# Gate projection, first-product phase: PE, DVE and Activation all in hand order, operand builds cut into steps, one more result held on chip

A Trainium2 kernel in Tile, reviewed for correctness before it was run.

## The reference

~~~python
import jax, jax.numpy as jnp
from jax import lax
import numpy as np
D_MODEL = 1024
BATCH = 1
SEQ = 1024
DEPTH = 1
EPS = 1e-6
POOL_WINDOWS = (2, 4, 8, 16)
N_POOL_GROUPS = len(POOL_WINDOWS)
POOL_WIDTH = D_MODEL // 2
POOL_GC = POOL_WIDTH // N_POOL_GROUPS
HEAD_DIM = 64
N_Q_HEADS = (D_MODEL // 2) // HEAD_DIM
N_KV_HEADS = 2
GROUP = N_Q_HEADS // N_KV_HEADS
ATTN_WIDTH = N_Q_HEADS * HEAD_DIM
KV_WIDTH = N_KV_HEADS * HEAD_DIM
WINDOW = 128
BLOCK = 128
NEG_INF = -1e30
ROPE_THETA = 500000.0
ROT_DIM = HEAD_DIM // 4
N_BRANCHES = 2
GATE_WIDTH = N_BRANCHES * D_MODEL
IN_SPLITS = (POOL_WIDTH, POOL_WIDTH + ATTN_WIDTH, POOL_WIDTH + ATTN_WIDTH + KV_WIDTH,
             POOL_WIDTH + ATTN_WIDTH + 2 * KV_WIDTH)
IN_WIDTH = POOL_WIDTH + ATTN_WIDTH + 2 * KV_WIDTH + GATE_WIDTH
D_FF = 4 * D_MODEL
kernel_name = "hybrid_pool_swa_sink_gated_block"
def _rmsnorm(x, g):
    xf = x.astype(jnp.float32)
    r = lax.rsqrt(jnp.mean(xf * xf, axis=-1, keepdims=True) + EPS)
    return (xf * r * g.astype(jnp.float32)).astype(x.dtype)
def _partial_rotary(t, cos, sin):
    half = ROT_DIM // 2
    t1 = t[..., :half]
    t2 = t[..., half:ROT_DIM]
    c = cos[None, :, None, :].astype(t.dtype)
    s = sin[None, :, None, :].astype(t.dtype)
    return jnp.concatenate([t1 * c - t2 * s, t2 * c + t1 * s, t[..., ROT_DIM:]], axis=-1)
def _multiscale_pool(u, w_pool, pool_scale):
    B, S, _ = u.shape
    uf = u.astype(jnp.float32)
    cs = jnp.pad(jnp.cumsum(uf, axis=1), ((0, 0), (1, 0), (0, 0)))
    t = jnp.arange(S)
    pooled = []
    for gi, w in enumerate(POOL_WINDOWS):
        c = cs[..., gi * POOL_GC:(gi + 1) * POOL_GC]
        upper = c[:, 1:]
        lower = jnp.pad(c[:, :S + 1 - w], ((0, 0), (w - 1, 0), (0, 0)))
        count = jnp.minimum(t + 1, w).astype(jnp.float32)[None, :, None]
        pooled.append((upper - lower) / count)
    pooled = jnp.stack(pooled, axis=2)
    diff = (pooled - uf.reshape(B, S, N_POOL_GROUPS, POOL_GC)).astype(u.dtype)
    mixed = jnp.einsum('bsgc,gcd->bsgd', diff, w_pool)
    return mixed.reshape(B, S, POOL_WIDTH) * pool_scale
def _sliding_window_sink_attention(q, k, v, sinks):
    B, S = q.shape[0], q.shape[1]
    nb = S // BLOCK
    qb = q.reshape(B, nb, BLOCK, N_KV_HEADS, GROUP, HEAD_DIM)
    def with_prev(t):
        tb = t.reshape(B, nb, BLOCK, N_KV_HEADS, HEAD_DIM)
        prev = jnp.pad(tb[:, :-1], ((0, 0), (1, 0), (0, 0), (0, 0), (0, 0)))
        return jnp.concatenate([prev, tb], axis=2)
    kk = with_prev(k)
    vv = with_prev(v)
    scale = HEAD_DIM ** -0.5
    s = jnp.einsum('bnqhgd,bnkhd->bnhgqk', qb, kk).astype(jnp.float32) * scale
    qi = jnp.arange(BLOCK)[:, None]
    kj = jnp.arange(2 * BLOCK)[None, :]
    rel = qi + BLOCK - kj
    band = (rel >= 0) & (rel < WINDOW)
    has_prev = (jnp.arange(nb) > 0)[:, None, None] | (kj >= BLOCK)[None]
    valid = band[None] & has_prev
    s = jnp.where(valid[None, :, None, None], s, NEG_INF)
    sink = jnp.broadcast_to(sinks.astype(jnp.float32).reshape(1, 1, N_KV_HEADS, GROUP, 1, 1),
                            s.shape[:-1] + (1,))
    p = jax.nn.softmax(jnp.concatenate([s, sink], axis=-1), axis=-1)[..., :-1]
    o = jnp.einsum('bnhgqk,bnkhd->bnqhgd', p.astype(v.dtype), vv)
    return o.reshape(B, S, ATTN_WIDTH)
def setup_inputs(seed: int = 0) -> dict:
    key = jax.random.key(seed)
    ks = jax.random.split(key, 16)
    nrm = jax.random.normal
    f32 = jnp.float32
    def gain(k):
        return 1.0 + 0.1 * nrm(k, (DEPTH, D_MODEL), f32)
    return {
        "x": nrm(ks[0], (BATCH, SEQ, D_MODEL), f32),
        "g_mix_pre": gain(ks[1]),
        "w_in": nrm(ks[2], (DEPTH, D_MODEL, IN_WIDTH), f32) * D_MODEL ** -0.5,
        "b_in": 0.02 * nrm(ks[3], (DEPTH, IN_WIDTH), f32),
        "w_pool": nrm(ks[4], (DEPTH, N_POOL_GROUPS, POOL_GC, POOL_GC), f32) * POOL_GC ** -0.5,
        "pool_scale": 1.0 + 0.1 * nrm(ks[5], (DEPTH, POOL_WIDTH), f32),
        "attn_sinks": 0.5 * nrm(ks[6], (DEPTH, N_Q_HEADS), f32),
        "w_branch_pool": nrm(ks[7], (DEPTH, POOL_WIDTH, D_MODEL), f32) * POOL_WIDTH ** -0.5,
        "w_branch_attn": nrm(ks[8], (DEPTH, ATTN_WIDTH, D_MODEL), f32) * ATTN_WIDTH ** -0.5,
        "w_out": nrm(ks[9], (DEPTH, D_MODEL, D_MODEL), f32) * D_MODEL ** -0.5,
        "g_mix_post": gain(ks[10]),
        "g_mlp_pre": gain(ks[11]),
        "w_up": nrm(ks[12], (DEPTH, D_MODEL, D_FF), f32) * D_MODEL ** -0.5,
        "w_down": nrm(ks[13], (DEPTH, D_FF, D_MODEL), f32) * D_FF ** -0.5,
        "g_mlp_post": gain(ks[14]),
    }
def reference(x, g_mix_pre, w_in, b_in, w_pool, pool_scale, attn_sinks, w_branch_pool,
              w_branch_attn, w_out, g_mix_post, g_mlp_pre, w_up, w_down, g_mlp_post):
    B, S, _ = x.shape
    pos = jnp.arange(S, dtype=jnp.float32)
    inv_freq = ROPE_THETA ** (-jnp.arange(0, ROT_DIM, 2, dtype=jnp.float32) / ROT_DIM)
    ang = pos[:, None] * inv_freq[None, :]
    cos, sin = jnp.cos(ang), jnp.sin(ang)
    for l in range(DEPTH):
        h = _rmsnorm(x, g_mix_pre[l])
        proj = jnp.einsum('bsd,de->bse', h, w_in[l]) + b_in[l]
        u_pool, q, k, v, gates = jnp.split(proj, IN_SPLITS, axis=-1)
        y_pool = _multiscale_pool(u_pool, w_pool[l], pool_scale[l])
        q = _partial_rotary(q.reshape(B, S, N_Q_HEADS, HEAD_DIM), cos, sin)
        k = _partial_rotary(k.reshape(B, S, N_KV_HEADS, HEAD_DIM), cos, sin)
        v = v.reshape(B, S, N_KV_HEADS, HEAD_DIM)
        y_attn = _sliding_window_sink_attention(
            q.reshape(B, S, N_KV_HEADS, GROUP, HEAD_DIM), k, v, attn_sinks[l])
        g = jax.nn.sigmoid(gates.astype(jnp.float32)).astype(x.dtype)
        g_pool, g_attn = g[..., :D_MODEL], g[..., D_MODEL:]
        merged = (g_pool * jnp.einsum('bsc,cd->bsd', y_pool, w_branch_pool[l])
                  + g_attn * jnp.einsum('bsc,cd->bsd', y_attn, w_branch_attn[l]))
        mix = jnp.einsum('bsd,de->bse', merged, w_out[l])
        x = x + _rmsnorm(mix, g_mix_post[l])
        h2 = _rmsnorm(x, g_mlp_pre[l])
        ff = jnp.einsum('bsf,fd->bsd',
                        jnp.square(jax.nn.relu(jnp.einsum('bsd,df->bsf', h2, w_up[l]))), w_down[l])
        x = x + _rmsnorm(ff, g_mlp_post[l])
    return x
_drawn_inputs = setup_inputs
def setup_inputs(seed=0):
    import zlib
    import numpy as np
    out = dict(_drawn_inputs(seed))
    spreads = {}
    factors = {'b_in': 3.3, 'attn_sinks': 8.0}
    for name, (base, spread) in spreads.items():
        noise = np.random.default_rng([zlib.crc32(name.encode()), seed]).standard_normal(out[name].shape)
        drawn = base * np.exp(spread * noise) if base else spread * noise
        out[name] = __import__('jax').numpy.asarray(drawn.astype(out[name].dtype))
    for name, factor in factors.items():
        out[name] = (out[name] * factor).astype(out[name].dtype)
    return out
~~~

## The kernel before

This version passed the check below.

Parts that the change does not touch are left out, as marked.

~~~python
import numpy as np
from contextlib import ExitStack
import concourse.bass as bass
import concourse.tile as tile
from concourse import mybir
from concourse._compat import with_exitstack
F32 = mybir.dt.float32
F32R = mybir.dt.float32r
AF = mybir.ActivationFunctionType
ALU = mybir.AluOpType
AX = mybir.AxisListType
P = 128
S = 1024
D = 1024
NT = S // P
NK = D // P
EPS = 1e-6
NEG = -1e30
WINDOWS = (2, 4, 8, 16)
NH = 8
HD = 64
ROT = 16
THETA = 500000.0
F = 4096
NF = F // P
HEAD_ORDER = (0, 4, 1, 5, 2, 6, 3, 7)
PASSES = ((0, 0), (0, 1), (1, 0))
C_ID = 0
C_MASK = C_ID + P
C_COS = C_MASK + 2 * P
C_SIN = C_COS + NT * 8
C_CNT = C_SIN + NT * 8
C_N = C_CNT + 16
V_G = 0
V_BU = V_G + 8
V_BG = V_BU + 4
V_PS = V_BG + 16
V_ONE = V_PS + 4
V_N = V_ONE + 1
@with_exitstack
def block_kernel(ctx: ExitStack, tc, xt, x, consts, vecs, sinks, b_qkv, g_post, g_mlp, g_mlp_post,
# ... lines 42 to 44 left out
    cp = ctx.enter_context(tc.tile_pool(name="cp", bufs=1))
    bcp = ctx.enter_context(tc.tile_pool(name="bcp", bufs=2))
    st = ctx.enter_context(tc.tile_pool(name="st", bufs=3))
    wp = ctx.enter_context(tc.tile_pool(name="wp", bufs=6))
    sp = ctx.enter_context(tc.tile_pool(name="sp", bufs=3))
    psa_pool = tc.tile_pool(name="psa", bufs=1, space=bass.MemoryType.PSUM)
# ... lines 51 to 56 left out
    def stage(shape):
        return st.tile([P] + shape, F32, tag="st", name=nm("st"))
    def wslot(shape):
        return wp.tile([P] + shape, F32R, tag="wh", name=nm("wh"))
    yp_pool = tc.tile_pool(name="yy", bufs=4, side="right")
    yy = yp_pool.__enter__()
    ga_ = ctx.enter_context(tc.tile_pool(name="ga", bufs=6))
    ap_pool = tc.tile_pool(name="ap", bufs=1)
    ap_ = ap_pool.__enter__()
    def at(tag, bufs, shape, dt=F32):
        return ap_.tile([P] + shape, dt, tag=tag, name=nm(tag), bufs=bufs)
    def bank(tag, shape=None):
        return psum["pool"].tile([P] + (shape or [512]), F32, tag=tag, name=nm(tag), bufs=psum["bufs"][tag])
    def small(n=8, tag="sm"):
        return sp.tile([P, n], F32, tag=tag, name=nm(tag))
    def flat(t):
        return t.rearrange("p a b -> p (a b)")
    def f32(ap):
        return ap.bitcast(F32)
    def split(hi, lo, src, eng=dve, first=None):
        if first is None:
            act.copy(hi, src)
        else:
            first.tensor_copy(hi, src)
        eng.tensor_tensor(lo, src, f32(hi), ALU.subtract)
    def rsqrt(out_r, sums, n):
# ... lines 83 to 96 left out
    ROOT_D = D ** -0.5
# ... lines 98 to 116 left out
    cst = cp.tile([P, C_N], F32, name="cst")
    vec = cp.tile([P, V_N], F32, name="vec")
    snk = cp.tile([P, NH], F32, name="snk")
    nsnk = cp.tile([P, NH], F32, name="nsnk")
    r1 = cp.tile([P, NT], F32, name="r1")
    eps = cp.tile([P, 1], F32, name="eps")
    dve.memset(eps, EPS)
    pad = sp.tile([P, 32], F32, name="pad", bufs=1)
# ... lines 125 to 127 left out
    ident = cst[:, C_ID:C_ID + P]
    from_prev = cst[:, C_MASK:C_MASK + P].bitcast(mybir.dt.uint32)
    own_t = cst[:, C_MASK + P:C_MASK + 2 * P]
    neg = pad[:, :1]
    def bcast(src, n):
        t = bcp.tile([P, 1024], F32, tag="bc", name=nm("bc"))
        nc.sync.dma_start(t[:, :n], src.unsqueeze(0).broadcast_to([P, n]))
        return t
    xpool = tc.tile_pool(name="xp", bufs=16, side="right", reuse_waits="tile")
    xp = xpool.__enter__()
    xs_ = []
    wq, wkv = [], []
    nc.sync.dma_start(vec, vecs)
    def mm_q(n, k, bq):
        for j, (xh, h) in enumerate(PASSES):
            pe.matmul(bq, xs_[k][n // 4][:, xh, n % 4 * P:(n % 4 + 1) * P], wq[k][:, h, :],
                      start=k == 0 and j == 0, stop=k == NK - 1 and j == 2)
    def bkv_of(n):
        return bkv[n // 2 * 2][:, n % 2, :] if n < 4 else bkv[n][:, 0, :]
    def mm_kv(n, k, joint=False):
        for j, (xh, h) in enumerate(PASSES):
            pe.matmul(bkv_of(n), xs_[k][n // 4][:, xh, n % 4 * P:(n % 4 + 1) * P],
                      wkv[k // 2][:, h, k % 2, :], start=k == 0 and j == 0 and not (joint and n % 2),
                      stop=k == NK - 1 and j == 2 and not (joint and n % 2 == 0))
    bq01 = bank("sc", [2, 512])
    bq = {0: bq01[:, 0, :], 1: bq01[:, 1, :], 2: bank("mm"), 3: bank("mm")}
    bkv = {0: bank("at", [2, 256]), 2: bank("at", [2, 256])}
    bss = bank("at", [NT])
    sq = at("qkv", 3, [S])
    ones = vec[:, V_ONE:V_ONE + 1]
    for k in range(NK):
# ... lines 159 to 167 left out
        halves_ = [xp.tile([P, 2, 512], F32R, tag="x", name=nm("x")) for _ in range(2)]
        gk = vec[:, V_G + k:V_G + k + 1]
        q = wslot([2, 512]) if k < 6 else ga_.tile([P, 2, 512], F32R, tag="ga", name=nm("wq"))
        if k % 2 == 0:
            wkv.append(ga_.tile([P, 2, 2, 256], F32R, tag="ga", name=nm("wkv")))
# ... lines 173 to 182 left out
        else:
            act.activation(xs, xs, AF.Square)
            (pool if k < NK - 1 else dve).tensor_tensor(sq, sq, xs, ALU.add)
        xs_.append(halves_)
        wq.append(q)
# ... lines 188 to 203 left out
    for th in range(2):
        for kh in range(2):
            y[th][kh] = yy.tile([P, 2, 512], F32, tag="y", name=nm("y"))
    qts = {}
    tfs = {}
    def pre_qkv(n):
# ... lines 210 to 219 left out
        b = sp.tile([P, 10, 2, 8], F32, tag="rb", name=nm("rb"), bufs=1)
# ... lines 221 to 231 left out
    def post_qkv(n):
        tf = tfs.pop(n)
        t = tf[:, :768].rearrange("p (h d) -> p h d", d=HD)
        if n:
            bt, bk = bank("at"), bank("at")
        else:
            b = bank("sc", [2, 512])
            bt, bk = b[:, 0], b[:, 1]
        for m in range(4):
# ... lines 241 to 256 left out
    SCALE = HD ** -0.5
    def wide(ap):
        return ap.unsqueeze(1).unsqueeze(1).broadcast_to([P, 2, 2, P])
    def score(n, g):
# ... lines 261 to 265 left out
        s4 = scores[n][:, :, 2 * g:2 * g + 2, :]
        sb = bank("sc", [2, 2, 256])
        for i in range(2):
            m = 2 * g + i
# ... lines 270 to 280 left out
    def softmax_max(n):
        s8 = scores[n].rearrange("p a b k -> p (a b) k")
        nmx, es, den = (sp.tile([P, NH], F32, tag=t, name=nm(t)) for t in ("nmx", "es", "den"))
# ... lines 284 to 299 left out
    def attend_t(n):
        s8 = scores.pop(n)
        pt = [at("s4", 4, [NH, P], F32R) for _ in range(2)]
        for kv in range(2):
            b = bank("at", [4, P])
            for m in range(4):
                pe.transpose(b[:, m], s8[:, kv, m], ident)
# ... lines 307 to 315 left out
    def attend_v(n):
        pt, pc = probs.pop(n)
        yb = bank("at", [4, P])
        mms = [(v, p, kv, j) for v, p in (((vs[n - 1], pt), (dvs[n], pc)) if n else ((vs[0], pt),))
               for j in ((0, 0), (1, 0), (0, 1)) for kv in range(2)]
# ... lines 321 to 326 left out
    rb = bcp.tile([P, 1024], F32, tag="bc", name="rb_all")
    def make_rb():
        for th in range(2):
            b = bank("mm")
            for i in range(4):
                n = 4 * th + i
# ... lines 333 to 340 left out
    def mm_fm(bs, whi, wlo, rhs, nk):
        for k in range(nk):
# ... lines 343 to 345 left out
            for th in range(2):
                pe.matmul(bs[th], wlo[:, k, :], rhs(k, 0, th), start=False, stop=k == nk - 1)
    def xr(k, hl, th):
        return xs_[k][th][:, hl, :]
    OPERAND = {1: "B11", 2: "B21", 3: "B22", 4: "T4", 5: "T1", 6: "T2", 7: "T3"}
    class Pairs:
        def __init__(self, src, big, result, close_first, close0, close1):
# ... lines 353 to 355 left out
            self.raw, self.w, self.sums, self.f0, self.b1 = {}, {}, {}, {}, {}
        def load(self, f, t=None):
            t = stage([NK, P]) if t is None else t
            nc.sync.dma_start(t, self.src[f])
            self.raw[f] = t
        def operand(self, p, i):
            r0, r1_ = self.raw[2 * p], self.raw.get(2 * p + 1)
            if i in (5, 6, 3):
                if p not in self.sums:
                    self.sums[p] = ga_.tile([P, 2, 4, P], F32, tag="ga", name=nm("ws"))
                    dve.tensor_tensor(self.sums[p][:, 0], r1_[:, :4], r1_[:, 4:], ALU.add)
                src, s2 = self.sums[p][:, 0], self.sums[p][:, 1]
                if i == 6:
                    dve.tensor_tensor(s2, src, r0[:, :4], ALU.subtract)
                    src = s2
                elif i == 3:
                    src = r0[:, 4:]
                    dve.tensor_tensor(src, src, s2, ALU.subtract)
            elif i == 7:
                src = r0[:, :4]
                dve.tensor_tensor(src, r0[:, :4], r1_[:, :4], ALU.subtract)
# ... lines 377 to 380 left out
            self.w[p, i] = t
        def prepare(self, p):
            self.load(2 * p)
            self.operand(p, 1)
            self.operand(p, 2)
        def mm(self, b, p, i, kts=range(4), after=False):
            w, xo = self.w[p, i], self.X[OPERAND[i]]
            for kt in kts:
                for j, (wh, xh) in enumerate(PASSES):
                    pe.matmul(b, w[:, wh, kt, :], xo[kt][:, xh, :], start=not after and kt == 0 and j == 0,
                              stop=kt == 3 and j == 2, skip_group_check=after)
        def m1(self, p, b, f=None):
            self.b1[p] = b
            self.mm(b, p, 1)
# ... lines 395 to 432 left out
    def ar(shape):
        return ga_.tile([P] + shape, F32R, tag="ga", name=nm("ar"))
    def load_u(gi):
        ws = stage([NK, P])
        nc.sync.dma_start(ws, w_u[gi])
        def parts():
            wu[gi] = wslot([NK, P]), wslot([NK, P])
            split(*wu[gi], ws)
        between[1].append(parts)
# ... lines 442 to 450 left out
    def u_half(gi, th):
        if th == 0:
            ut[gi] = ga_.tile([P, S], F32, tag="ga", name=nm("u"))
        (whi, wlo), u = wu[gi], ut[gi]
        sl = slice(th * 512, (th + 1) * 512)
        b = bank("mm")
        mms = [(k, xh, 0) for k in range(NK) for xh in range(2)] + [(k, 0, 1) for k in range(NK)]
        for j, (k, xh, h) in enumerate(mms):
            pe.matmul(b, (whi, wlo)[h][:, k, :], xr(k, xh, th), start=j == 0, stop=j == len(mms) - 1)
            if j == 7:
                flush(between[th])
            if j % 2:
                yield 2 * 0.227
        dve.tensor_tensor(u[:, sl], b, rb[:, sl], ALU.mult)
        if th == 1 and gi < 2:
            nc.sync.dma_start(u_dram[gi], u)
        elif th == 1:
            us[gi] = u
    def wb_half(gi, dj):
        if dj == 0:
            wt[gi] = ga_.tile([P, D], F32, tag="ga", name=nm("wt"))
        (whi, wlo), t = wb[gi], wt[gi]
        sl = slice(dj * 512, (dj + 1) * 512)
        b = bank("mm")
        for j, (ph, w) in enumerate(((0, whi), (1, whi), (0, wlo))):
            pe.matmul(b, wpts[0][:, ph, gi, :], w[:, sl], start=j == 0, stop=j == 2)
        yield 3 * 0.227
        def out():
            act.copy(t[:, sl], b)
# ... lines 480 to 484 left out
    def others():
        for n in range(4, NT):
            flush(late)
            bq[n] = bank("mm")
            for k in range(NK):
                mm_q(n, k, bq[n])
                yield 3 * 0.227
            if n == NT - 1:
                load_u(3)
                flush(between[1])
            bkv[n] = bank("at" if n == 4 else "mm", [1, 256])
            for k in range(NK):
                mm_kv(n, k)
                yield 3 * 0.12
            if n == 4:
                late.append(lambda: pre_qkv(4))
            else:
                pre_qkv(n)
        wps = stage([4, P])
        nc.sync.dma_start(wps, w_pool)
        between[0].append(lambda: split(wpt[:, 0], wpt[:, 1], wps))
        wpt = bcp.tile([P, 2, 4, P], F32R, tag="bc", name="wpt")
        wpts.append(wpt)
        for gi in (3, 2, 1, 0):
            load_wb(gi)
            if gi:
                load_u(gi - 1)
            yield from u_half(gi, 0)
            if gi < 3:
                yield from wb_half(gi + 1, 1)
            yield from u_half(gi, 1)
            yield from wb_half(gi, 0)
        yield from wb_half(0, 1)
    stream = others()
    owed = [0.0]
    def fill(t):
        owed[0] += t
        while owed[0] > 0:
            c = next(stream, None)
            if c is None:
                owed[0] = 0.0
                return
            owed[0] -= c
    def pool_in(gi, u, place):
        w = WINDOWS[gi]
        act.activation(u, u, AF.Identity, bias=vec[:, V_BU + gi:V_BU + gi + 1])
        src, step = u, 1
        while step < w:
            t = place()
            dve.tensor_tensor(t[:, step:], src[:, step:], src[:, :S - step], ALU.add)
            dve.tensor_copy(t[:, :step], src[:, :step])
            src, step = t, 2 * step
            yield
        dve.scalar_tensor_tensor(u[:, w - 1:], src[:, w - 1:], 1.0 / w, u[:, w - 1:], ALU.mult, ALU.subtract)
        dve.tensor_tensor(src[:, :w - 1], src[:, :w - 1], cst[:, C_CNT:C_CNT + w - 1], ALU.mult)
        dve.tensor_tensor(u[:, :w - 1], src[:, :w - 1], u[:, :w - 1], ALU.subtract)
        yield
    def y_place():
        return flat(yy.tile([P, 2, 512], F32, tag="y", name=nm("t")))
    def gate_first(f, b):
        dve.tensor_tensor(f, b, rb[:, :512], ALU.mult)
    def gate_close(m, f):
        act.activation(f, f, AF.Sigmoid, bias=vec[:, V_BG + m:V_BG + m + 1])
        nc.scalar.dma_start(z_dram[m], f)
    def gate_close0(m, f):
        dve.tensor_tensor(f[:, 512:], f[:, 512:], rb[:, 512:], ALU.mult)
        gate_close(m, f)
    def gate_close1(m, f):
        dve.tensor_tensor(f, f, rb, ALU.mult)
        gate_close(m, f)
    def gate_result():
        return flat(yy.tile([P, 2, 512], F32, tag="y", name=nm("z")))
    gt = Pairs(w_g, ar, gate_result, gate_first, gate_close0, gate_close1)
    raw_x = {}
    def load_x(kt, place):
        for k in (kt, 4 + kt):
            t = place()
            nc.sync.dma_start(t, xt[k])
            raw_x.setdefault(kt, []).append(t)
    def build_gate(kt, place):
        ab = raw_x.pop(kt)
        act.activation(ab[0], ab[0], AF.Identity, scale=vec[:, V_G + kt:V_G + kt + 1])
        gb = vec[:, V_G + 4 + kt:V_G + 5 + kt]
        a0, a1, b0, b1 = (t[:, th * 512:(th + 1) * 512] for t in ab for th in range(2))
        dve.tensor_tensor(a0, a1, a0, ALU.subtract)
        dve.scalar_tensor_tensor(a1, b1, gb, a1, ALU.mult, ALU.subtract)
        dve.scalar_tensor_tensor(b1, b1, gb, a0, ALU.mult, ALU.subtract)
        dve.scalar_tensor_tensor(b0, b0, gb, b1, ALU.mult, ALU.subtract)
        for name, src in (("T2", b1), ("T1", a0), ("T3", a1), ("T4", b0)):
            t = place()
            split(t[:, 0, :], t[:, 1, :], src)
            gt.X[name][kt] = t
    for kt in range(4):
        for n, (k, th) in (("B11", (kt, 0)), ("B21", (4 + kt, 0)), ("B22", (4 + kt, 1))):
            gt.X[n][kt] = xs_[k][th]
    LOW, HIGH = range(4), range(4, 8)
    with tc.manual_schedule(engines={mybir.EngineType.PE, mybir.EngineType.DVE, mybir.EngineType.Activation}):
        pre_qkv(0)
        pre_qkv(1)
        fill(5.4)
        post_qkv(0)
        pre_qkv(2)
        fill(2.8)
        score(0, 0)
        score_prev(0, 0)
        pre_qkv(3)
        score(0, 1)
        score_prev(0, 1)
        post_qkv(1)
        softmax_max(0)
        make_rb()
        softmax_exp(0, range(3))
        fill(3.0)
        score(1, 0)
        score_prev(1, 0)
        softmax_exp(0, range(3, 8))
        post_qkv(2)
        fill(0.7)
        score(1, 1)
        softmax_scale(0)
        score_prev(1, 1)
        softmax_max(1)
        fill(3.7)
        sums = {}
        def pump(k, gi):
            if gi not in sums:
                sums[gi] = pool_in(gi, us[gi], y_place)
            for _ in range(k):
                next(sums[gi])
        for n in range(NT):
            attend_t(n)
            if n == 0:
                softmax_exp(1, LOW)
            if n + 2 < NT:
                score(n + 2, 0)
            if n + 1 < NT:
                softmax_exp(n + 1, HIGH)
            if n + 2 < NT:
                score_prev(n + 2, 0)
            attend_own(n)
            if n + 1 < NT:
                softmax_scale(n + 1)
            flush(late)
            if n in (4, 5):
                pump(1, 3)
            elif n == 6:
                pump(1, 2)
            fill(3.8)
            if n + 2 < NT:
                score(n + 2, 1)
                score_prev(n + 2, 1)
                softmax_max(n + 2)
            if n + 3 < NT:
                post_qkv(n + 3)
            if n + 2 < NT:
                softmax_exp(n + 2, LOW)
            if n == 4:
                pump(1, 3)
            elif n == 5:
                pump(2, 3)
                nc.sync.dma_start(u_dram[3], us.pop(3))
            elif n == 6:
                pump(2, 2)
                load_x(0, lambda: at("qkv", 3, [S]))
            elif n == 7:
                pump(1, 2)
                nc.sync.dma_start(u_dram[2], us.pop(2))
                gt.prepare(0)
            fill(3.0 if n == NT - 1 else 4.4)
            attend_v(n)
            if n % 4 == 3:
                for kh in range(2):
                    nc.sync.dma_start(y_dram[n // 4 * 2 + kh], flat(y[n // 4][kh]))
        gt.prepare(1)
        fill(1e3)
        flush(between[0])
        flush(between[1])
        gt.prepare(2)
        build_gate(0, lambda: xp.tile([P, 2, 512], F32R, tag="x", name=nm("T")))
    ap_pool.__exit__(None, None, None)
    psa_pool.__exit__(None, None, None)
    psum["pool"] = ctx.enter_context(tc.tile_pool(name="ps", bufs=4, space=bass.MemoryType.PSUM,
                                                reuse_waits="tile"))
    psum["bufs"] = {"at": 4, "mm": 4}
    gp_pool = tc.tile_pool(name="gp", bufs=17, reuse_waits="tile")
    gp = gp_pool.__enter__()
    def g32(shape):
        return gp.tile([P] + shape, F32, tag="g", name=nm("g"))
    def gr(shape):
        return gp.tile([P] + shape, F32R, tag="g", name=nm("gr"))
    NG0, NHELD = 8, 5
    def first(p):
        gt.m1(p, bank("mm"), g32([S]) if 2 <= p < NHELD else None)
    def second(p):
        gt.m2(p)
        if p >= NHELD:
            nc.scalar.dma_start(z_dram[2 * p], gt.f0.pop(p))
    with tc.manual_schedule(engines={mybir.EngineType.PE}):
        first(0)
        first(1)
        first(2)
        second(0)
        gt.prepare(3)
        load_x(1, lambda: g32([S]))
        build_gate(1, lambda: gr([2, 512]))
        first(3)
        second(1)
        gt.prepare(4)
        first(4)
        second(2)
        gt.prepare(5)
        load_x(2, lambda: g32([S]))
        build_gate(2, lambda: gr([2, 512]))
        first(5)
        second(3)
        gt.prepare(6)
        first(6)
        second(4)
        load_x(3, lambda: ga_.tile([P, S], F32, tag="ga", name=nm("xr")))
        build_gate(3, lambda: gr([2, 512]))
        gt.prepare(7)
        first(7)
        second(5)
        second(6)
        second(7)
    asp = [[None, None], [None, None]]
    def load_attn():
        for kh in range(2):
            for th in range(2):
                ws = stage([2, 512])
                nc.sync.dma_start(flat(ws), y_dram[2 * th + kh])
                hi = xp.tile([P, 2, 512], F32R, tag="x", name=nm("yahi"))
                lo = xp.tile([P, 2, 512], F32R, tag="x", name=nm("yalo"))
                split(hi, lo, ws)
                asp[th][kh] = (hi, lo)
    for p in range(8):
        if NHELD <= p + 1 < 8:
            gt.f0[p + 1] = gate_result()
            nc.sync.dma_start(gt.f0[p + 1], z_dram[2 * p + 2])
        gt.load(2 * p)
        gt.load(2 * p + 1, g32([NK, P]) if p > 2 else None)
        for i in (6, 7, 5, 4, 3) if p < NG0 else (1, 6, 2, 7, 5, 4, 3):
            gt.operand(p, i)
        tag = "at" if p % 2 == 0 else "mm"
        if p >= NG0:
            gt.m1(p, bank(tag))
        gt.rest(p, gate_result(), bank(tag), bank(tag), bank(tag), then=load_attn if p == 7 else None)
    def gate_load(m):
        t = g32([S])
        nc.sync.dma_start(t, z_dram[m])
        return t
    def branch(w, rhs, z):
        whi, wlo = load_w(w, [4, P])
        bs = [bank("mm"), bank("mm")]
        mm_fm(bs, whi, wlo, rhs, 4)
        for th in range(2):
            sl = slice(th * 512, (th + 1) * 512)
            dve.tensor_tensor(z[:, sl], z[:, sl], bs[th], ALU.mult)
        return z
    def pool_part(gi):
        u = yy.tile([P, S], F32, tag="y", name=nm("d"))
        nc.sync.dma_start(u, u_dram[gi])
        if gi < 2:
            for _ in pool_in(gi, u, y_place):
                pass
        hi = xp.tile([P, S], F32R, tag="x", name=nm("yphi"))
        lo = xp.tile([P, S], F32R, tag="x", name=nm("yplo"))
        split(hi, lo, u)
        ysp[gi] = hi, lo
    ysp, za = {}, []
    for m in range(8):
        za.append(branch(w_ba[m], lambda k, hl, th: asp[th][k // 2][hl][:, k % 2, :], gate_load(8 + m)))
        if m in (2, 3, 5, 6):
            pool_part({2: 1, 3: 0, 5: 2, 6: 3}[m])
    mg = []
    def merge(m, zp):
        mt = []
        for th in range(2):
            sl = slice(th * 512, (th + 1) * 512)
            (pool if m < 6 else dve).tensor_tensor(zp[:, sl], zp[:, sl], za[m][:, sl], ALU.add)
            t = ar([2, 512]) if th == 1 and 1 <= m <= 6 else gr([2, 512])
            split(t[:, 0, :], t[:, 1, :], zp[:, sl])
            mt.append(t)
        mg.append(mt)
    wos = []
    def load_wo(k, tile_):
        s_ = stage([D])
        nc.sync.dma_start(s_, w_o[k])
        hi, lo = tile_("wohi"), tile_("wolo")
        split(hi, lo, s_)
        wos.append((hi, lo))
    def wo_early(name):
        return yy.tile([P, D], F32R, tag="y", name=nm(name))
    for m in range(8):
        if m in (4, 6):
            load_wo(m // 2 - 2, wo_early)
        zp = branch(wbp_dram[m], lambda k, hl, th: ysp[k][hl][:, th * 512:(th + 1) * 512], gate_load(m))
        if m < 7:
            merge(m, zp)
    xpool.__exit__(None, None, None)
    xqpool = tc.tile_pool(name="xq", bufs=4, side="right", reuse_waits="tile")
    xq = xqpool.__enter__()
    opool = tc.tile_pool(name="wo", bufs=12, side="right", reuse_waits="tile")
    wo = opool.__enter__()
    for k in range(2, NK):
        if k == 3:
            merge(7, zp)
            gpost_b = bcast(g_post, D)
            gmlp_b = bcast(g_mlp, D)
        load_wo(k, lambda name: wo.tile([P, D], F32R, tag="wo", name=nm(name)))
    def mean_sq(src_halves, junk_halves):
        a = small(2, "sq")
        for i in range(2):
            act.activation(junk_halves[i], src_halves[i], AF.Square, scale=ROOT_D, accum_out=a[:, i:i + 1])
        b = small()[:, :1]
        dve.tensor_scalar(b, a[:, 0:1], EPS, None, ALU.add)
# ... lines 801 to 807 left out
    def out_mm(n, ks):
        th, i = n // 4, n % 4
        if n not in obs:
            tag = "at" if n in (0,) else "mm"
            obs[n] = bank(tag), bank(tag)
        for k in ks:
            for hl in range(2):
                l = mg[k][th][:, hl, i * P:(i + 1) * P]
                for whl in range(2 - hl):
                    for dj in range(2):
                        pe.matmul(obs[n][dj], l, wos[k][whl][:, dj * 512:(dj + 1) * 512],
                                  start=k == 0 and hl == 0 and whl == 0, stop=k == NK - 1 and hl == 1)
    def out_post(n):
        bs = obs.pop(n)
        xs = stage([D])
        nc.sync.dma_start(xs, x[n])
        t = xq.tile([P, D], F32, tag="x1", name=nm("x1"))
# ... lines 825 to 837 left out
    def tr_block(th, k):
        b = bank("at", [4, P])
        for i in range(4):
            pe.transpose(b[:, i, :], hs[4 * th + i][:, k * P:(k + 1) * P], ident)
        return flat(b)
    def build_first():
        for kt in range(4):
            raw[kt] = g32([2, 512])
            for h, name in ((0, "B11"), (1, "B21")):
                b = tr_block(0, 4 * h + kt)
                t = gr([2, 512])
                split(t[:, 0, :], t[:, 1, :], b)
                act.copy(raw[kt][:, h, :], b)
                X[name][kt] = t
    def build_second(kt):
        b12, b22 = tr_block(1, kt), tr_block(1, 4 + kt)
        if kt % 2:
            tmp = stage([2, 512])
        else:
            tmp = ga_.tile([P, 2, 512], F32, tag="ga", name=nm("tt"))
        r11, r21 = raw[kt][:, 0, :], raw[kt][:, 1, :]
        t3, t2 = tmp[:, 0, :], tmp[:, 1, :]
        act.copy(t3, b12)
# ... lines 861 to 864 left out
        for name, src in (("T2", t2), ("T1", r11), ("T3", t3), ("B22", b22), ("T4", r21)):
            if name == "B22":
                t = ar([2, 512])
            else:
                t = (yy.tile([P, 2, 512], F32R, tag="y", name=nm(name)) if kt == 0 else
                     fp.tile([P, 2, 512], F32R, tag="T", name=nm(name)))
            split(t[:, 0, :], t[:, 1, :], src)
            X[name][kt] = t
    def up_close_first(f, b):
        act.activation(f, b, AF.Relu)
    f_odd = {}
    def up_close0(m, f):
        act.activation(f[:, 512:], f[:, 512:], AF.Relu)
        act.activation(f, f, AF.Square)
        def store():
            g = f_odd.pop(m + 1)
            t = g32([2, 512])
            s4 = bcp.tile([P, 1024], F32, tag="bc", name=nm("s4"))[:, :512]
            dve.tensor_tensor(t[:, 0, :], f[:, 512:], g[:, 512:], ALU.add)
# ... lines 884 to 901 left out
    def up_big(shape):
        return xq.tile([P] + shape, F32R, tag="x1", name=nm("wx"))
    up = Pairs(w_up, up_big, lambda: g32([S]), up_close_first, up_close0, up_close1)
    X = up.X
    for ks in (range(NK - 1), range(NK - 1, NK)):
        out_mm(0, ks)
        out_mm(1, ks)
# ... lines 909 to 912 left out
    for n in range(2, NT):
        if n == 5:
            out_mm(n, range(0))
            build_first()
            out_mm(n, range(0, NK))
        else:
            out_mm(n, range(NK))
        out_post(n)
        out_norm(n)
        if n == 5:
            for p in range(3):
                up.prepare(p)
    opool.__exit__(None, None, None)
    fpool = tc.tile_pool(name="fp", bufs=12, side="right", reuse_waits="tile")
    fp = fpool.__enter__()
    gfin_b = bcast(g_mlp_post, D)
    NP = NF // 2
    NF0 = 5
    A_OF = {1: 0, 7: 1, 2: 2, 4: 3, 5: 4, 6: 5, 3: 6}
    B_OF = {"B11": (0, 0), "B12": (0, 1), "B21": (1, 0), "B22": (1, 1)}
    NS = NF // 4
# ... lines 934 to 938 left out
    def w_block(name, s_):
        h, dj = B_OF[name]
        return w_rows[s_, h][:, :, dj * 512:(dj + 1) * 512]
    up.prepare(3)
    up.prepare(4)
    up.load(0)
    up.load(1)
    for p in range(4):
        up.m1(p, bank("mm"))
    def first_kt(kt):
        up.mm(b6, 0, 6, (kt,))
        up.mm(b7, 0, 7, (kt,))
    build_second(0)
    up.m2(0)
    up.m1(4, bank("mm"))
    build_second(1)
    up.operand(0, 6)
    up.m2(1)
    b6, b7 = bank("at"), bank("at")
    build_second(2)
    for i in (7, 5, 4, 3):
        up.operand(0, i)
    up.m2(4)
    up.m2(2)
# ... lines 963 to 968 left out
    def load_pair(p):
        up.load(2 * p)
        up.load(2 * p + 1, g32([NK, P]))
    load_pair(1)
    up.rest(0, ga_.tile([P, S], F32, tag="ga", name="f1_first"), b6, b7, bank("at"), done=(6, 7),
            b4=bank("mm"))
    for p in range(1, NP):
        first = p < NF0
        for i in (6, 7, 5, 4, 3) if first else (1, 6, 2, 7, 5, 4, 3):
            up.operand(p, i)
        tag = "at" if p % 2 == 0 else "mm"
        if p == NP - 1:
            for s_, (ft, wt) in ((0, (stage([2, 512]), stage([2, 512]))), (1, (stage([2, 512]), g32([2, 512]))),
                                 (2, (g32([2, 512]), g32([2, 512])))):
                nc.sync.dma_start(ft, f_block(A_OF[1], s_))
                nc.sync.dma_start(wt, w_block("B11", s_))
                early_raw[s_] = ft, wt
            fo = wslot([2, 512]), wslot([2, 512])
            split(*fo, early_raw[0][0])
            wo_ = gr([2, 512]), gr([2, 512])
            split(*wo_, early_raw[0][1])
            opers[1, 0] = fo, wo_
        if p < NP - 1:
            load_pair(p + 1)
        if not first:
            up.m1(p, bank(tag))
        flush()
        up.rest(p, g32([S]), bank(tag), bank(tag), bank(tag))
    flush()
    fpool.__exit__(None, None, None)
# ... lines 999 to 1001 left out
    rpool = tc.tile_pool(name="rp", bufs=24, side="right", reuse_waits="tile")
    rp = rpool.__enter__()
    dl = ctx.enter_context(tc.tile_pool(name="dl", bufs=16, reuse_waits="tile"))
    def acc4(name):
        return [dl.tile([P, 512], F32, tag="acc", name=nm(name), bufs=16) for _ in range(4)]
    def raw_tile():
        return dl.tile([P, 2, 512], F32, tag="raw", name=nm("raw"), bufs=4)
    sq = sp.tile([P, 2, NT], F32, tag="fsq", name="fsq", bufs=1)
    rr = sp.tile([P, NT], F32, tag="frr", name="frr", bufs=1)
    junk = dl.tile([P, 512], F32, tag="junk", name="junk", bufs=1)
    res, xf = {}, {}
    def resident(name, s_):
        t = rp.tile([P, 2, 512], F32, tag="w", name=nm(name))
# ... lines 1015 to 1020 left out
    def operands(i, s_):
# ... lines 1022 to 1024 left out
        else:
# ... lines 1026 to 1029 left out
            if i == 1:
                wt = res["B11", s_]
            elif i == 5:
                resident("B12", s_)
                wt = res["B11", s_]
                dve.tensor_tensor(wt, res["B12", s_], wt, ALU.subtract)
            elif i == 2:
                wt = streamed("B21", s_)
            elif i == 3:
                resident("B22", s_)
                wt = res["B22", s_]
            elif i == 6:
                wt = res["B11", s_]
                dve.tensor_tensor(wt, res["B22", s_], wt, ALU.subtract)
            elif i == 7:
                wt = res["B12", s_]
                dve.tensor_tensor(wt, res["B22", s_], wt, ALU.subtract)
# ... lines 1047 to 1068 left out
    def load_x1(n):
        t = rp.tile([P, 2, 512], F32, tag="w", name=nm("xf"))
# ... lines 1071 to 1083 left out
    PRODUCTS = (1, 5, 2, 3, 6, 7, 4)
    LATE = 3
# ... lines 1086 to 1088 left out
    AHEAD = 2
# ... lines 1090 to 1092 left out
    for j, (i, s_) in enumerate(steps):
        if j + AHEAD < len(steps):
            operands(*steps[j + AHEAD])
        if s_ == 0 and i not in (2, 3):
            tag = "mm" if i in (5, 7) else "at"
            banks[i] = [bank(tag) for _ in range(4)]
        bs = banks[{2: 1, 3: 5}.get(i, i)]
        if i != 4 or s_ < NS - LATE:
            down_mm(i, s_, bs, i in (2, 3), [(s_, k2, t) for k2 in range(2) for t in range(4)])
            if s_ < NS - 1:
                continue
        elif s_ < NS - 1:
            continue
        for t in range(4):
            if i == 1:
                act.copy(u[t], bs[t])
            elif i == 5:
                act.copy(v[t], bs[t])
            elif i == 2:
                act.copy(c11[t], bs[t])
                fin_half(t, 0, c11[t])
            elif i == 3:
                act.copy(c12[t], bs[t])
            elif i == 6:
                dve.tensor_tensor(u[t], u[t], bs[t], ALU.add)
                dve.tensor_tensor(c12[t], c12[t], u[t], ALU.add)
                dve.tensor_tensor(v[t], v[t], u[t], ALU.add)
                fin_half(t, 1, c12[t])
            elif i == 7:
                dve.tensor_tensor(v[t], v[t], bs[t], ALU.add)
                dve.tensor_tensor(u[t], u[t], bs[t], ALU.add)
# ... lines 1124 to 1142 left out
def _layout(inputs):
# ... lines 1144 to 1169 left out
    return [
        ("xt", c(x.T).reshape(NK, P, S)),
        ("x", x.reshape(NT, P, D)),
        ("consts", consts),
# ... lines 1174 to 1178 left out
        ("g_mlp_post", a["g_mlp_post"][0]),
        ("w_qkv", c(np.concatenate([q, w_in[:, 1024:1280]], axis=1)).reshape(NK, P, 768)),
        ("w_u", fm(w_in[:, :512], 4)),
        ("w_g", fm(w_in[:, 1280:], 16)),
        ("w_pool", c(a["w_pool"][0].transpose(2, 0, 1))),
        ("w_bp", a["w_branch_pool"][0].reshape(4, P, D)),
        ("w_ba", fm(a["w_branch_attn"][0].reshape(NH, HD, D)[list(HEAD_ORDER)].reshape(512, D), 8)),
        ("w_o", a["w_out"][0].reshape(NK, P, D)),
        ("w_up", fm(a["w_up"][0], NF)),
        ("w_dn", a["w_down"][0].reshape(NF, P, D)),
    ]
def kernel(**inputs):
    import concourse.bacc as bacc
    from concourse.bass_utils import run_bass_kernel_spmd
    nc = bacc.Bacc("TRN2", target_bir_lowering=False, num_devices=1, dynamic_dma_scratch_size=1024)
    arrays, args = {}, []
    for name, arr in _layout(inputs):
        arrays[f"in_{name}_dram"] = np.ascontiguousarray(arr)
        args.append(nc.dram_tensor(f"in_{name}_dram", arr.shape, F32, kind="ExternalInput").ap())
    x1 = nc.dram_tensor("x1_dram", (NT, P, D), F32, kind="Internal").ap()
    spill = nc.dram_tensor("spill_dram", (24, P, S), F32, kind="Internal").ap()
    wbp = nc.dram_tensor("wbp_dram", (8, P, 4, P), F32, kind="Internal").ap()
    fd = nc.dram_tensor("f_dram", (NF // 2, P, 7, 512), F32, kind="Internal").ap()
    out = nc.dram_tensor("out_0_dram", (NT, P, D), F32, kind="ExternalOutput").ap()
    with tile.TileContext(nc) as tc:
        block_kernel(tc, *args, x1, spill, wbp, fd, out)
    r = run_bass_kernel_spmd(nc, [arrays], core_ids=[0])
    return r.results[0]["out_0_dram"].reshape(1, S, D)
~~~

## The change

The phase that computes the first two Strassen products of the eight gate pairs now fixes the order of DVE and Activation as well as PE, so that operand splits and bank closings fall between matmul groups as planned. `build_gate` becomes a generator whose subtraction half and split half are taken in alternate trips, and the loading of each pair's weights is spread around `second(p)`. `NHELD` rises from 5 to 6, so one more half-finished result stays in SBUF instead of going through `z_dram`. The first weights of the remaining-products loop are loaded and split before the phase ends.

~~~diff
--- before.py
+++ after.py
@@ -569,12 +569,14 @@
         dve.tensor_tensor(a0, a1, a0, ALU.subtract)
         dve.scalar_tensor_tensor(a1, b1, gb, a1, ALU.mult, ALU.subtract)
         dve.scalar_tensor_tensor(b1, b1, gb, a0, ALU.mult, ALU.subtract)
         dve.scalar_tensor_tensor(b0, b0, gb, b1, ALU.mult, ALU.subtract)
+        yield
         for name, src in (("T2", b1), ("T1", a0), ("T3", a1), ("T4", b0)):
             t = place()
             split(t[:, 0, :], t[:, 1, :], src)
             gt.X[name][kt] = t
+        yield
     for kt in range(4):
         for n, (k, th) in (("B11", (kt, 0)), ("B21", (4 + kt, 0)), ("B22", (4 + kt, 1))):
             gt.X[n][kt] = xs_[k][th]
     LOW, HIGH = range(4), range(4, 8)
@@ -659,9 +661,10 @@
         fill(1e3)
         flush(between[0])
         flush(between[1])
         gt.prepare(2)
-        build_gate(0, lambda: xp.tile([P, 2, 512], F32R, tag="x", name=nm("T")))
+        for _ in build_gate(0, lambda: xp.tile([P, 2, 512], F32R, tag="x", name=nm("T"))):
+            pass
     ap_pool.__exit__(None, None, None)
     psa_pool.__exit__(None, None, None)
     psum["pool"] = ctx.enter_context(tc.tile_pool(name="ps", bufs=4, space=bass.MemoryType.PSUM,
                                                 reuse_waits="tile"))
@@ -671,43 +674,39 @@
     def g32(shape):
         return gp.tile([P] + shape, F32, tag="g", name=nm("g"))
     def gr(shape):
         return gp.tile([P] + shape, F32R, tag="g", name=nm("gr"))
-    NG0, NHELD = 8, 5
+    NG0, NHELD = 8, 6
     def first(p):
         gt.m1(p, bank("mm"), g32([S]) if 2 <= p < NHELD else None)
     def second(p):
         gt.m2(p)
         if p >= NHELD:
             nc.scalar.dma_start(z_dram[2 * p], gt.f0.pop(p))
-    with tc.manual_schedule(engines={mybir.EngineType.PE}):
+    def later_builds():
+        for kt in (1, 2, 3):
+            load_x(kt, lambda: g32([S]) if kt < 3 else ga_.tile([P, S], F32, tag="ga", name=nm("xr")))
+            yield from build_gate(kt, lambda: gr([2, 512]))
+    with tc.manual_schedule(engines={mybir.EngineType.PE, mybir.EngineType.DVE, mybir.EngineType.Activation}):
+        builds = later_builds()
         first(0)
         first(1)
-        first(2)
-        second(0)
-        gt.prepare(3)
-        load_x(1, lambda: g32([S]))
-        build_gate(1, lambda: gr([2, 512]))
-        first(3)
-        second(1)
-        gt.prepare(4)
-        first(4)
-        second(2)
-        gt.prepare(5)
-        load_x(2, lambda: g32([S]))
-        build_gate(2, lambda: gr([2, 512]))
-        first(5)
-        second(3)
-        gt.prepare(6)
-        first(6)
-        second(4)
-        load_x(3, lambda: ga_.tile([P, S], F32, tag="ga", name=nm("xr")))
-        build_gate(3, lambda: gr([2, 512]))
-        gt.prepare(7)
-        first(7)
-        second(5)
-        second(6)
-        second(7)
+        for p in range(NG0):
+            if p + 2 < NG0:
+                first(p + 2)
+                next(builds)
+            if p + 3 < NG0:
+                gt.load(2 * p + 6)
+                gt.operand(p + 3, 1)
+            second(p)
+            if p + 3 < NG0:
+                gt.operand(p + 3, 2)
+            elif p == 5:
+                gt.load(0)
+                gt.load(1)
+                gt.operand(0, 6)
+            elif p == 6:
+                gt.operand(0, 7)
     asp = [[None, None], [None, None]]
     def load_attn():
         for kh in range(2):
             for th in range(2):
@@ -720,15 +719,14 @@
     for p in range(8):
         if NHELD <= p + 1 < 8:
             gt.f0[p + 1] = gate_result()
             nc.sync.dma_start(gt.f0[p + 1], z_dram[2 * p + 2])
-        gt.load(2 * p)
-        gt.load(2 * p + 1, g32([NK, P]) if p > 2 else None)
-        for i in (6, 7, 5, 4, 3) if p < NG0 else (1, 6, 2, 7, 5, 4, 3):
+        if p:
+            gt.load(2 * p)
+            gt.load(2 * p + 1, g32([NK, P]) if p > 2 else None)
+        for i in (6, 7, 5, 4, 3) if p else (5, 4, 3):
             gt.operand(p, i)
         tag = "at" if p % 2 == 0 else "mm"
-        if p >= NG0:
-            gt.m1(p, bank(tag))
         gt.rest(p, gate_result(), bank(tag), bank(tag), bank(tag), then=load_attn if p == 7 else None)
     def gate_load(m):
         t = g32([S])
         nc.sync.dma_start(t, z_dram[m])
~~~

## The check

The check is the build for the chip, then a run in the instruction-level simulator with its race detector on. The run must end, and the outputs must be finite and agree with the reference within bounds. The ways it can end:

A. it passes
B. a data race: two accesses to the same memory (SBUF, PSUM or DRAM) that nothing orders, a PSUM bank conflict among them
C. a semaphore race: a wait that different increments can meet, or an increment or clear that is not ordered with a wait and can change what the wait sees
D. deadlock or hang: instructions wait on each other for ever, whether the build finds the cycle, the simulator stops, or the run times out
E. NaN or inf turns up in an output or on the way
F. wrong values: finite, but they differ from the reference by more than the check allows
G. a read of memory that was never written or still holds another tile's data, or an access out of bounds
H. the build refuses the kernel: no space, an operand or instruction that the hardware rules do not allow, or a check of the builder such as low-precision accumulation
I. the chip stops the program with an error

## The review, before the run

The main risk is a slot cycle. DVE and Activation can no longer run ahead, so no first write on them may need a slot whose release depends on work written behind it on the same engine. `m1`, `m2`, `rest` and the end of `operand` are not shown. The counts assume that `m1` writes `f` and that operands 1 and 2 come from `wp`, or from `ga` through `ar`.

**Generator trips.** `later_builds` covers kt 1, 2, 3 with two yields each, six in all. `next(builds)` runs for `p + 2 < NG0`, p = 0..5, six times. The sixth resume finishes the kt=3 splits and stops at the last yield, so there is no StopIteration. Every `gt.X["T1".."T4"]` entry exists before `rest(0)`. The `kt` lambda is called at once inside `load_x`, so it sees the right value.

**gp, 17 slots.**
- p=0: f0[2] and two raw x tiles, 3.
- p=1: f0[3] and four T tiles, 8; the raw pair is then free, 6.
- p=2: f0[4] and two raw, 9.
- p=3: f0[5] and four T, 14, then 12.
- p=4: raw x goes to `ga`.
- p=5: four T, 16.

The peak is 16, and 12 T plus 4 held leave one slot. The later `g32([NK, P]) if p > 2` fits: f0[2] closes in `rest(2)`, and one slot is free regardless.

**ga, 6 slots, the tightest place.** Take the worst likely case, operands 1 and 2 of p ≥ 3 in `ga`. At p=4, after `first(6)`, w(4,2), w(5,2) and w(6,2) live; two `xr` make 5 and w(7,1) makes 6. `second(4)` frees w(4,2), and w(7,2) makes 6 again. At p=5, `first(7)` frees w(7,1), the splits free both `xr`, `second(5)` frees w(5,2), and the sums tile of `gt.operand(0, 6)` is the third. It fits exactly. If those operands use `wp` instead, its 6 slots see at most 5 once `first(0)` has run.

**st, 3 slots.** One `load(2 * p + 6)` is live at a time, released by `operand(p + 3, 2)`. Then `load(0)` and `load(1)` hold two. The `if p:` guard keeps p=0 from reloading.

**yy, 4 slots.** f0[0], f0[1], f0[6] and f0[7] fill it. `second(6)` and `second(7)` spill the last two, so the result tile for `rest(0)` gets a slot.

**PSUM "mm", 4 banks.** `first(p + 2)` comes before `second(p)`, so three banks live. `m2` continues in its own bank with `start=False`. Other groups start in other banks, so no has_written bits are cleared under it (the Trainium skill, "PSUM — Partial Sum Buffer": a clear reaches one bank).

**Cross-engine cycles.** PE `first(p + 3)` needs `operand(p + 3, 1)`, traced before `second(p)`. DVE's close of p waits for PE `second(p)`, which needs w(p,2) from an earlier trip. `operand(p + 3, 2)` follows that close and is needed only by `second(p + 3)`. Every edge points backwards in program order. The scalar-queue spill of p=6 sits in Activation order before `operand(0, 7)` and waits only for earlier work.

**Spill against reload.** `second` stores z_dram[12] and z_dram[14] for p ≥ 6. The rest loop reloads for `NHELD <= p + 1 < 8`, that is 6 and 7, the same indices. f0[5] stays in `gt.f0`.

**Values.** `operand(0, 6)` reads r0[:, :4] before `operand(0, 7)` overwrites it. The remaining `(5, 4, 3)` keeps the 6, 7, 5, 4, 3 order, and `s2` exists before 3 needs it. The arithmetic in `build_gate` is unchanged, and kt=0 is drained in full by `for _ in build_gate(0, ...)`. The first products read only B11 and B21, which are x tiles present from the start.

**Build.** No pool grew. The removed `p >= NG0` branch was dead with NG0 = 8. `first` is rebound only later.

**Least trust:** `ga` at p=4, where six of six slots are taken under a hand-fixed order and the allocation rule is in unseen lines.

A 0.82, B 0.02, C 0.01, D 0.09, E 0.01, F 0.02, G 0.01, H 0.02, I 0.00

Forecast: A.

## The result

The version passed the check.

## An earlier try

An earlier version of this change deadlocked:

~~~text
DeadlockException: Deadlock detected!
Tile bc_611_3859 (needed by I-3860, InstDMACopy from kernel.py::134) is waiting for a slot of tag 'bc' of pool 'bcp' (bufs=2); all of that tag's slots are held by bc_610_3857, rb_all_468.
Tile z_358_2272 (needed by I-2273, InstTensorCopy from kernel.py::396) is waiting for a slot of tag 'y' of pool 'yy' (bufs=4); all of that tag's slots are held by z_315_2011, z_317_2026, z_342_2179, z_351_2227.
Tile st_376_2430 (needed by I-2431, InstDMACopy from kernel.py::359) is waiting for a slot of tag 'st' of pool 'st' (bufs=3); all of that tag's slots are held by st_363_2300, st_364_2302, st_375_2428.
If the tiles on a line above must be live at the same time, raise bufs= for their tag or give some of them another tag.
  line 1201, in kernel: with tile.TileContext(nc) as tc:
~~~

From that version to this one:

~~~diff
--- before.py
+++ after.py
@@ -669,19 +669,19 @@
     psum["pool"] = ctx.enter_context(tc.tile_pool(name="ps", bufs=4, space=bass.MemoryType.PSUM,
                                                 reuse_waits="tile"))
     psum["bufs"] = {"at": 4, "mm": 4}
     gp_pool = tc.tile_pool(name="gp", bufs=17, reuse_waits="tile")
     gp = gp_pool.__enter__()
     def g32(shape):
         return gp.tile([P] + shape, F32, tag="g", name=nm("g"))
     def gr(shape):
         return gp.tile([P] + shape, F32R, tag="g", name=nm("gr"))
-    NG0, NHELD = 8, 5
+    NG0, NHELD = 8, 6
     def first(p):
         gt.m1(p, bank("mm"), g32([S]) if 2 <= p < NHELD else None)
     def second(p):
         gt.m2(p)
         if p >= NHELD:
             nc.scalar.dma_start(z_dram[2 * p], gt.f0.pop(p))
     def later_builds():
         for kt in (1, 2, 3):
             load_x(kt, lambda: g32([S]) if kt < 3 else ga_.tile([P, S], F32, tag="ga", name=nm("xr")))
~~~

## Which parts matter

Each of these was run through the same check:

- the change without its part at lines 573 to 573 (from `for name, src in (("T2", b1), ("T1", a0), ("T3", a1), ("T4", b0)):`) of the kernel before: was refused by the build ("StopIteration:  /   line 1201, in kernel: block_kernel(tc, *args, x1, spill, wbp, fd, out) /   line 695, in block_kernel: next(builds)")
- the change without its part at lines 577 to 577 (from `for kt in range(4):`) of the kernel before: was refused by the build ("StopIteration:  /   line 1201, in kernel: block_kernel(tc, *args, x1, spill, wbp, fd, out) /   line 695, in block_kernel: next(builds)")

## Why

**Slots of `yy`: the place the earlier try decides.** `first(p)` hands `m1` a `g32` tile only for `2 <= p < NHELD`. Otherwise the result tile comes from `gate_result`, which takes one of the four slots of tag "y".

With `NHELD` at 5, the tiles in `yy` are f0[0], f0[1], f0[5], f0[6] and f0[7], in that code order. The tool names five z tiles. z_315, z_317, z_342 and z_351 hold the slots, and z_358 waits. The count matches one to one, if `m1` makes the tile when `f` is None. The waiting copy is at line 396, just below the visible lines of `m1`, which fits.

In code order, the holder f0[5] is first written by `first(5)` in trip p=3. The waiter f0[7] is first written by `first(7)` in trip p=5. The spill that would free f0[5] stands in `second(5)`, later in that same trip. The copy into f0[7] therefore waits for a spill placed behind it.

DVE and Activation now follow the written order, so neither can run ahead. If the copy is on DVE, the closing `dve.tensor_tensor(f, b, rb[:, :512], ALU.mult)` is probably stuck behind it. If it is on Activation, the issue of `nc.scalar.dma_start(z_dram[2 * p], gt.f0.pop(p))` probably is.

The kernel before also wrote `first(7)` ahead of `second(5)` with `NHELD` 5, and it passed. There only PE was in hand order, so the closing of f0[5] could overtake the waiting copy.

In the other two lines of the message the waiting tiles come later in the code. By their names, st_363 and st_364 fit `gt.load(0)` and `gt.load(1)`, and st_375 and st_376 fit the loads of the next loop's p=1. The "bc" line shows `rb_all` still held. Both read as consequences: the work that releases them lies behind the stuck copy.

With `NHELD` at 6, f0[5] moves to `gp`. Then `yy` carries f0[0], f0[1], f0[6] and f0[7], exactly four, and no first write of the phase has to wait for the spill of another gate result. That constant is the only difference between the two tries.

**Slots of `gp`.** The extra held tile must fit there. After the splits of kt=3 there are 12 T tiles and four held results, 16 of 17. The raw x tiles of kt=3 come from `ga_`; placing that pair in `gp` as well would take all 17 at the third T tile of that build, and the last T tile would need the slot of the raw tile that `a0` and `a1` share, whose last read comes just before. That is a count and was not run.

**Trips of the generator.** `next(builds)` runs for p = 0 to 5, six times. Three builds with two yields each give six stops. Leaving out either `yield` leaves three stops, and both runs were refused with StopIteration at `next(builds)`. This confirms the count.

**Spill against reload.** `if p >= NHELD` in `second` and `NHELD <= p + 1 < 8` in the next loop use the same name, so the stored rows are the reloaded rows. A literal 5 left in the reload would replace the held f0[5] with a row not spilled for it (not run).

**In-place operands.** `gt.operand(0, 6)` reads `r0[:, :4]` in `ALU.subtract` before `gt.operand(0, 7)` overwrites it. Swapping them would give finite wrong values (not run). The shortened list `(5, 4, 3)` keeps the old order of the five operands.

**What is not settled.** The pass shows that `ga`, `wp`, `st` and the PSUM banks suffice. It does not show the margin, because the tail of `operand` and the bodies of `m2` and `rest` are left out. Nothing shown measures whether the new order is faster.

## On a chip

No run on a chip is shown, so real timing, speed and numerics there stay open. The Trainium skill's page "PSUM — Partial Sum Buffer" says that the hardware neither arbitrates nor stalls on a bank collision and that accumulation mistakes raise no error, so a chip run still needs the comparison with the reference.

## The review in hindsight

The forecast was right. The review named a slot cycle as the main risk, because "DVE and Activation can no longer run ahead". The step that decided it was the `yy` count: "f0[0], f0[1], f0[6] and f0[7] fill it." That is the pool in which the earlier try stuck, and the count shows why the present version fits.

The generator count, "six times", was also right, and the two runs with a `yield` left out bear it out.

One real weakness is the ranking. The least trust went to `ga` at p=4, on an assumption about unseen lines. `yy` was just as full, four of four, and its count follows from `first`, `gate_result` and `bufs=4`, given that `m1` makes the result tile when `f` is None. Asking what `NHELD` 5 would do would have shown a fifth tile at `first(7)`, ahead of the spill in `second(5)`. That would have made `NHELD` visible as a condition for the new order rather than a side adjustment.

## What to carry to other kernels

When a region that fixed the order of one engine is widened to others, recount every pool in written order. A first write that used to wait while other work overtook it can become a deadlock if the release is written after it. Check constants that decide which pool a tile comes from together with the order, and count the pool that gains the tile as well as the one that loses it. When a generator is stepped by hand, count its yields against the calls to `next`.
